# A change to a kernel

A Trainium2 kernel in raw Bass. Each change is traced through the code before it is run; then its result is given, and at the end why.

## The inputs

From the reference program:

~~~python
D_MODEL = 1024
BATCH = 1
SEQ = 256
DEPTH = 1
HEAD_DIM = 64
POOL_WIDTH = D_MODEL // 4
POOL_WINDOWS = (2, 4, 8, 16)
POOL_GROUPS = len(POOL_WINDOWS)
POOL_GROUP_DIM = POOL_WIDTH // POOL_GROUPS
ATTN_WIDTH = D_MODEL - POOL_WIDTH
ATTN_HEADS = ATTN_WIDTH // HEAD_DIM
DILATION_CFG = ((128, 1), (512, 4), (2048, 16))
N_DIL = len(DILATION_CFG)
HEADS_PER_DIL = ATTN_HEADS // N_DIL
ATTN_OUT_WIDTH = HEADS_PER_DIL * HEAD_DIM
IN_PROJ_WIDTH = POOL_WIDTH + 3 * ATTN_WIDTH
OUT_PROJ_WIDTH = POOL_WIDTH + ATTN_OUT_WIDTH
ROT_DIM = HEAD_DIM // 4
ROPE_THETA = 500000.0
D_FF = 11 * D_MODEL // 4
CONV_WIDTH = 3
BLOCK = 128
NORM_EPS = 1e-6
N_MOD = 6
DEPTH_2 = 2
ROPE_THETA_2 = 10000.0
Q_BLOCK = 128
A_HEADS = 8
A_HEAD_DIM = 64
IDX_HEADS = 8
IDX_DIM = 64
DSA_TOPK_MAX = 256
B_HEADS = 8
B_HEAD_DIM = 64
MOBA_BLOCK = 256
MOBA_TOPK = 3
MOBA_Q_CHUNK = 16
EVEN_IN_COLS = int(sum(EVEN_COLS))
EVEN_SPLITS = tuple(int(c) for c in np.cumsum(EVEN_COLS)[:-1])
C_HEADS = 16
def setup_inputs(seed=0):
    out = dict(first_inputs(seed))
    for name, value in second_inputs(seed + 1).items():
        if name != "x":
            out[name + "_2"] = value
    return out
def setup_inputs(seed=0):
    import zlib
    import numpy as np
    out = dict(_drawn_inputs(seed))
    spreads = {}
    factors = {'b_pool': 3.189,
     'conv_b': 4.742,
     'attn_norm_2': 3.709,
     'ffn_norm_2': 8.0,
     'final_norm_2': 2.838,
     'mla_q_norm_2': 8.0,
     'mla_kv_norm_2': 8.0,
     'peer_w_q_2': 3.669,
     'peer_sub_keys_2': 3.68,
     'peer_u_2': 4.106,
     'peer_v_2': 3.675}
    for name, (base, spread) in spreads.items():
        noise = np.random.default_rng([zlib.crc32(name.encode()), seed]).standard_normal(out[name].shape)
        drawn = base * np.exp(spread * noise) if base else spread * noise
        out[name] = __import__('jax').numpy.asarray(drawn.astype(out[name].dtype))
    for name, factor in factors.items():
        out[name] = (out[name] * factor).astype(out[name].dtype)
    return out
~~~

## The kernel

This version passes the check below. Parts that the changes do not touch are left out, as marked.

~~~python
import numpy as np
import concourse.bass as bass
from concourse import mybir
from contextlib import ExitStack
F32 = mybir.dt.float32
U32 = mybir.dt.uint32
I32 = mybir.dt.int32
ALU = mybir.AluOpType
ACT = mybir.ActivationFunctionType
AX = mybir.AxisListType
D = 1024
NEG = -1.0e30
LOW = -3.0e38
EPS = 1e-6
D_FF = 2816
NG = 11
NW = 4
ROW = 2 * D
LAG = 2
NB = 6
PACE = (296.0, 216.3, 243.3)
C_ID, C_MASK, C_FREQ, C_SGN, C_IOTA, C_END = 0, 128, 1152, 1264, 1376, 1392
PROJ = {
    "win": (D, [(512 * i, 512) for i in range(5)]),
    "hyi": (D, [(0, 512), (512, 128), (640, 512), (1152, 72), (1224, 512), (1736, 512), (2248, 512)]),
    "hyo": (D, [(0, 512), (512, 512)]),
    "mli": (D, [(0, 512), (512, 512), (1024, 32)]),
    "muq": (768, [(512 * i, 512) for i in range(3)]),
    "mkv": (256, [(512 * i, 512) for i in range(4)]),
# ... lines 30 to 35 stand in the diff
def by_vector(l, t, hd, j):
    return j % 2 == 1 and (hd < 4 and not ((l, t) == (0, 0) and hd < 2) or (l, t) == (1, 1))
ROUNDS = [(l, tile, hd) for l in range(2) for tile in range(2) for hd in range(8)]
def order():
    steps = []
    def put(*step):
        steps.append(step)
    def ada():
        for i in range(12):
            put("ada", i, 0)
            yield
            put("ada", i, 1)
            if i not in (0, 4, 8, 10):
                put("total", i - 1)
            if i in (9, 11):
                yield
            if i in (3, 7, 9, 11):
                put("total", i)
                for n in range({3: 0, 7: 6, 9: 8, 11: 10}[i], i + 1):
                    put("finish", n)
            elif i in (5, 6):
                put("finish", i - 1)
            yield
    def projection(name, tiles):
        K, cols = PROJ[name[0]]
        for c in range(len(cols)):
            for k0 in range(0, K // 128, 4):
                for t in tiles:
                    put("mm", name, tiles, c, k0, t)
                    yield 0.85 * min(4, K // 128 - k0)
            for t in tiles:
                put("evac", name, c, t)
    def attention(name, units, cost):
        for u in range(units + 2):
            if u < units:
                put("score", name, u)
            if 1 <= u <= units:
# ... lines 73 to 78 left out
    mods = ada()
    for _ in range(8):
# ... lines 81 to 84 left out
    win = projection(("win",), (0, 1))
    next(win)
    put("mod", "x1")
    put("angles")
    for n, _ in enumerate(win, 1):
# ... lines 90 to 94 left out
    for n, _ in enumerate(attention(("a1",), 8, 1.0)):
# ... lines 96 to 100 left out
    put("wout")
# ... lines 102 to 105 left out
    put("up", 0, 0)
# ... lines 107 to 109 left out
    for ch in range(11):
        put("up", ch, 1)
        if 1 <= ch <= 5:
            next(mods)
        if ch == 5:
            put("gfold")
    put("warm")
    for c in range(2):
        for k in range(22):
            put("down", 0, c, k)
# ... lines 120 to 125 left out
    def down_later():
        for c, ks in ((1, range(8, 22)), (1, range(8)), (0, range(22))):
            for k in ks:
                put("down", 1, c, k)
                yield
    later = down_later()
    for _ in range(14):
        next(later)
    def hybrid(t):
# ... lines 135 to 143 left out
        yield from projection(("hyi", t), (t,))
# ... lines 145 to 150 left out
        yield from projection(("hyo", t), (t,))
    def mla(t):
# ... lines 153 to 160 left out
        yield from projection(("mli", t), (t,))
        put("sq", f"m{t}q")
        put("sq", f"m{t}kv")
        yield 1.0
        put("norm", f"m{t}q")
        put("norm", f"m{t}kv")
        put("lin", t)
        yield from projection(("muq", t), (t,))
        yield from projection(("mkv", t), (t,))
# ... lines 170 to 174 left out
        yield from projection(("mlo", t), (t,))
    def choose(t, l):
# ... lines 177 to 184 left out
        put("keys", t, l)
        def pick(g):
            for part, units in enumerate((3.0, 3.0, 2.5, 2.5, 2.5, 2.5, 0.5)):
                put("pick", t, l, g, part)
                yield units
        picking = iter(())
        for g in range(4):
            for k0 in (0, 4):
                put("mm", ("wq", t, l), (t,), g, k0, t)
                yield 3.4
                for _, units in zip(range(4), picking):
                    yield units
# ... lines 197 to 200 left out
        else:
            left.append(picking)
# ... lines 203 to 205 left out
    for n in range(len(picks) + LAG):
        step = []
        if n < len(picks):
            if picks[n] == (1, 1, 1, 0):
                step.append(("hold",))
            step.append(("u", *picks[n]))
        if n >= LAG:
            step.append(("v", *picks[n - LAG]))
        experts.append(step)
    at = [0]
    def upto(n):
        while at[0] < min(n, len(experts)):
            steps.extend(experts[at[0]])
            at[0] += 1
    def together(until, total, *slow):
        first, spent = at[0], 0.0
        for gen in slow:
            for units in gen:
                spent += units or 1.0
# ... lines 225 to 227 left out
    for _ in hy:
        if steps[-1][0] in ("score", "turn", "value"):
            for _ in zip(range(2), later):
# ... lines 231 to 258 left out
def program(nc, a, out):
    ctx = ExitStack()
    with ctx:
        def sb(name, cols, dt=F32):
            return ctx.enter_context(nc.sbuf_tensor(name, [128, cols], dt))
# ... lines 264 to 267 left out
        xs = sb("xs", 2 * D)
        hs = sb("hs", 2 * D)
        hTs = sb("hTs", 8 * 256)
        late = sb("late", D)
        tabs = sb("tabs", 4 * 112)
        small = sb("small", 512)
        wring = sb("wring", NW * 2048)
        gring = sb("gring", NG * ROW)
# ... lines 276 to 284 left out
        w_landed = [sem(f"w_landed{i}") for i in range(NW + len(HELD))]
# ... lines 286 to 289 left out
            sem(n) for n in ("l_first", "l_cols", "l_x", "l_bias0", "l_bias1", "l_gains", "l_tabs", "l_pool", "l_late"))
        stored = sem("stored")
        w_read = sem("w_read")
        vec, ada_read, ms_done, h_ready, x_ready, roped, top_ready, angle, gains_free, ones_ready = (
            sem(n) for n in ("vec", "ada_read", "ms_done", "h_ready", "x_ready", "roped", "top_ready", "angle",
                             "gains_free", "ones_ready"))
        gate_in, chosen, dotted, weighted, y_added, row_added = (
            sem(n) for n in ("gate_in", "chosen", "dotted", "weighted", "y_added", "row_added"))
        sq_done, rt_done, exp_done, silu_exp, sin_done, ffn_act, gate_exp, act_done, diag_ready = (
            sem(n) for n in ("sq_done", "rt_done", "exp_done", "silu_exp", "sin_done", "ffn_act", "gate_exp",
                             "act_done", "diag_ready"))
        summed = sem("summed")
        held = sem("held")
        ident = consts[:, C_ID:C_ID + 128]
        def mask(g, t):
            return consts[:, C_MASK + 256 * g + 128 * (1 - t):C_MASK + 256 * g + 256]
        iota = consts[:, C_IOTA:C_IOTA + 16]
        freq = consts[:, C_FREQ:C_FREQ + 112]
        sgn = consts[:, C_SGN:C_SGN + 112]
        x = [xs[:, D * t:D * (t + 1)] for t in range(2)]
        h = [hs[:, D * t:D * (t + 1)] for t in range(2)]
        hT = hTs[:, :].rearrange("p (k s) -> p k s", k=8)
        norm_cols = small[:, 368:392]
        cc = tabs[:, 0:224].rearrange("p (t c) -> p t c", t=2)
        ss = tabs[:, 224:448].rearrange("p (t c) -> p t c", t=2)
# ... lines 315 to 320 stand in the diff
        vrow = [gring[:, ROW * i + D:ROW * (i + 1)] for i in range(NG)]
        gain = [gring[:, D * i:D * (i + 1)] for i in (9, 10, 11, 13)]
        cw = keep[:, 0:128]
        crow = keep[0:8, 128:256]
        cwT = keep[:, 256:344]
        cwT_and_norms = keep[:, 256:368]
        ones = keep[:, 384:512]
        cT8 = small[:, 0:8]
        cact = small[:, 12:20]
        mod = gring[:, 16 * D:22 * D]
        sh_m, sc_m, gt_m, sh_f, sc_f, gt_f = (mod[:, D * i:D * (i + 1)] for i in range(6))
        poolB = gring[:, 6 * D:8 * D].rearrange("p (s g t) -> p s g t", s=2, g=4)
        bp = gring[:, 8 * D:8 * D + 512]
        wp = gring[0:64, 8 * D + 512:8 * D + 768].rearrange("p (g c) -> p g c", g=4)
        accs = [gring[:, 12 * D + 512 * i:12 * D + 512 * i + 512] for i in range(2)]
        proj = keep[:, 1024:6144].rearrange("p (t c) -> p t c", t=2)
        cat = hs[:, 0:1024].rearrange("p (t c) -> p t c", t=2)
        mixT = hs[0:64, 1024:2048].rearrange("p (g t) -> p g t", g=4)
        qkT = work[:, 3072:6144].rearrange("p (b s) -> p b s", b=12)
        angb = work[:, 0:1120].rearrange("p (b t c) -> p b t c", b=5, t=2)
        ybuf = work[:, 3072:5120].rearrange("p (t c) -> p t c", t=2)
        gT = keep[:, 512:512 + 22 * 256].rearrange("p (j s) -> p j s", j=22)
        conv = [work[:, 1024 + 512 * i:1024 + 512 * (i + 1)] for i in range(4)]
        pj = work[:, 3072:5632]
# ... lines 345 to 365 left out
        norm_n = {s[1]: n for s, n in counted(("xnorm", "norm")).items() if s[0] == "norm"}
        h_n = {s[1]: n for n, s in enumerate((s for s in steps if s[0] == "mod" or (
            s[0] == "norm" and (s[1][0] in "hcm" or s[1][:3] == "fin"))), 1)}
        x_n = {s[1]: n for s, n in counted(("add",)).items()}
        unit_n = {s[1:]: n for s, n in counted(("score",)).items()}
        chosen_n = {s[1:4]: n for s, n in counted(("pick",)).items() if s[4] == 6}
        chosen_n = {key: n // 7 for key, n in chosen_n.items()}
        dot_n = {s[1:]: n for s, n in counted(("u",)).items()}
        picks = list(dot_n)
        sum_n = {s[1:]: n for n, s in enumerate((s for s in steps if s[0] == "v" and not by_vector(*s[1:])), 1)}
        add_n = {s[1:]: n for n, s in enumerate((s for s in steps if s[0] == "v" and by_vector(*s[1:])), 1)}
        first_sum, last_sum, last_add = set(), set(), {}
        for tile in ((0, 0), (0, 1), (1, 0), (1, 1)):
            sums = [key for key in sum_n if key[0:2] == tile]
            first_sum.add(sums[0])
            last_sum.add(sums[-1])
            last_add[tile] = ([sum_n[sums[-1]]], [n for key, n in add_n.items() if key[0:2] == tile])
        round_n = {r: n for n, r in enumerate(ROUNDS, 1)}
        last_of = [("v", l, t, 7, 15) for l, t in ((0, 0), (0, 1), (1, 0), (1, 1))]
        y_n = {(s[1], s[2]): n for n, s in enumerate(last_of, 1)}
        roped_n = {}
        for s in steps:
            if s[0] == "evac" and (s[1][0], s[2]) == ("win", 3) or s[0] == "mrope" or (
                    s[0] == "evac" and s[1][0] == "hyi" and s[2] < 6):
                roped_n[s] = len(roped_n) + 1
        loads = []
        for s in steps:
            if s[0] == "ada":
                loads.append((s, 1))
            elif s[0] == "mm" and s[5] == s[2][0]:
                loads.append((("mm", s[1], s[3], s[4]), 1))
            elif s[0] == "keys":
                loads.append((s, 1))
# ... lines 399 to 405 stand in the diff
        for n, key in enumerate(HELD):
            w_at[key] = (NW + n, 16)
        ringed = [load for load in loads if load[0] not in HELD]
        for n, (key, parts) in enumerate(ringed):
            tally[n % NW] += 16 * parts
            w_at[key] = (n % NW, tally[n % NW])
            w_before[key] = ringed[n - NW][0] if n >= NW else None
        use = {}
        w_free = {s: (ada_read, 2 * s[1] + s[2] + 1) for s, _ in loads if s[0] == "ada"}
        def norm_small(name):
            m = 2 if name == "x" else 1
            n = 0 if name == "x" else norm_n[name]
            at = 32 + 16 * (n % 8)
            return [small[:, at + m * i:at + m * (i + 1)] for i in range(8)]
        def unit_small(name, u):
            at = 160 + 8 * (unit_n[(name, u)] % 16)
            return small[:, at:at + 8]
        def unit(name, u):
            if name[0] == "a1":
                t, hh = u // 4, u % 4
                segs = []
                for g in range(3):
                    hd = 4 * g + hh
                    r = 64 * (hd % 2)
                    segs.append((qkT[r:r + 64, hd // 2, 128 * t:128 * t + 128], qkT[r:r + 64, 6 + hd // 2, :],
# ... lines 431 to 433 left out
            if name[0] == "ml":
                ob = work[:, 3072:4096]
                return t, [(mqT[:, u, :], mkT[0:96, u, :], lambda kt: mv[:, kt, 64 * u:64 * u + 64],
                            mask(3, t))], float(np.float32(96 ** -0.5)), ob[:, 64 * u:64 * u + 64]
# ... lines 438 to 458 left out
        def tensor_engine(eng):
# ... lines 460 to 473 left out
            def ready(key):
                b, n, _ = use[key]
                pe.wait_ge(emptied[b], n)
            def turn(key, srcs, who=None):
                for i0 in range(0, len(srcs), 4):
                    b, ps = take((*key, i0), who)
                    grp = srcs[i0:i0 + 4]
                    c = grp[0].shape[1]
# ... lines 482 to 488 left out
            def columns():
                pe.wait_ge(l_cols, 80)
                b, ps = take("cols", "vec")
# ... lines 492 to 496 left out
            def hturn(name, *_):
# ... lines 498 to 501 left out
            def lhs_of(name, t):
                cols = slice(128 * t, 128 * t + 128) if name[0] == "win" else slice(0, 128)
                if name[0] == "mkv":
                    return lambda k: hT[:, 6 + k, cols]
                return lambda k: hT[:, k, cols]
            def lhs_ready(name, t):
                key = {"win": ("hT", f"x{t}"), "hyi": ("hT", f"h{t}"), "mli": ("hT", f"m{t}"), "hyo": ("obT", "hy", t),
                       "mlo": ("obT", "ml", t), "muq": ("lin", t), "mkv": ("lin", t)}.get(name[0])
                if name[0] == "wq":
# ... lines 511 to 513 left out
            def mm(name, tiles, c, k0, t):
                K, cols = PROJ[name[0]]
                kt, n = K // 128, cols[c][1]
                nk = min(4, kt - k0)
                if k0 == 0 and t == tiles[0]:
                    for tl in tiles:
                        take(("mm", name, c, tl), "act" if name[0] == "wq" else "vec" if name[0] in (
                            "hyo", "mlo") or name[0] == "hyi" and c < 6 else None)
                b, n_full, _ = use[("mm", name, c, t)]
                ps = PS[:, 512 * b:512 * b + n]
                key = ("mm", name, c, k0)
                s, landed = w_at[key]
                pe.wait_ge(w_landed[s], landed)
                lhs_ready(name, t)
                lhs = lhs_of(name, t)
                for k in range(k0, k0 + nk):
                    ins = pe.e.matmul(ps, lhs(k), slot[s][:, k - k0, 0:n], start=(k == 0), stop=(k == kt - 1))
                if k0 + nk == kt:
# ... lines 532 to 538 left out
            def pool():
                pe.wait_ge(l_pool, 64)
                for t in range(2):
                    ready(("mm", ("win",), 0, t))
# ... lines 543 to 548 left out
                for t in range(2):
                    pe.wait_ge(roped, roped_n[("evac", ("win",), 3, t)])
# ... lines 551 to 559 left out
                for t in range(2):
                    for i0 in (0, 4, 8):
                        ready(("qk", t, i0))
                    for c in (3, 4):
                        ready(("mm", ("win",), c, t))
            def score(name, u):
                t, segs, _, _ = unit(name, u)
                if u == 0 and name[0] == "ml":
# ... lines 568 to 570 left out
                    for c in range(4):
                        ready(("mm", ("mkv", t), c, t))
                nk = 128 * (t + 1)
                for g, (q, k, _, _) in enumerate(segs):
                    b, ps = take(("score", name, u, g), "vec")
                    pe.e.matmul(ps[:, 0:nk], q, k[:, 0:nk], start=True, stop=True).then_inc(full[b], 1)
# ... lines 577 to 580 left out
            def value(name, u):
                t, segs, _, _ = unit(name, u)
# ... lines 583 to 586 left out
                if name[0] == "hy" and u == 0:
                    ready(("mm", ("hyi", t), 6, t))
# ... lines 589 to 598 left out
            def apart(key, lhs, kt, groups, banks):
                for t in range(2):
                    for c in groups:
                        b, ps = take((*key, t, c))
                        for k in range(kt):
                            load = ("wout", c, 0)
                            s, landed = w_at[load]
                            pe.wait_ge(w_landed[s], landed)
                            ins = pe.e.matmul(ps, lhs(k, t), slot[s][:, k % 4, :], start=(k == 0), stop=(k == kt - 1))
                            w_free[load] = (full[b], use[(*key, t, c)][1])
                        ins.then_inc(full[b], 1)
            def wout():
# ... lines 611 to 613 left out
            def down(t, c, k):
                if (t, c, k) == (0, 0, 0):
                    for ch in range(11):
                        ready(("uv", ch))
                if t == 0 and k == 0:
                    take(("dn", c), ("vec", "act")[c])
                load = ("down", c, k - k % 4)
                s, landed = w_at[load]
                pe.wait_ge(w_landed[s], landed)
                first, last = (0, 21) if t == 0 or c == 0 else (8, 7)
                ps = ybank[c] if t else PS[:, 512 * use[("dn", c)][0]:512 * use[("dn", c)][0] + 512]
                ins = pe.e.matmul(ps, gT[:, k, 128 * t:128 * t + 128], slot[s][:, k % 4, :], start=(k == first),
# ... lines 626 to 630 left out
                elif t and load not in HELD and k in (11, 15, 19, 21):
# ... lines 632 to 634 left out
            def up(ch, half):
                if half or ch == 0:
                    if half == 0 or ch:
                        take(("ug", ch), "vec")
                        take(("uv", ch), "vec")
                c0, n = ((0, 128) if half == 0 else (128, 128)) if ch == 0 else (0, 256)
                if ch == 0:
                    for _, i0 in h_groups(f"f{half}"):
                        ready(("hT", f"f{half}", i0))
                for key, off in ((("ug", ch), 0), (("uv", ch), 256)):
                    b, n_full, _ = use[key]
                    for j in range(2):
                        for k in range(8):
                            s, landed = w_at[("up", ch, k // 4)]
                            pe.wait_ge(w_landed[s], landed)
                            ins = pe.e.matmul(PS[:, 512 * b + 256 * j + c0:512 * b + 256 * j + c0 + n],
                                              slot[s][:, k % 4, off + 128 * j:off + 128 * j + 128], hT[:, k, c0:c0 + n],
                                              start=(k == 0), stop=(k == 7))
                    if half or ch:
                        ins.then_inc(full[b], 1)
                        for g in range(2):
                            w_free[("up", ch, g)] = (full[b], n_full)
            def hqk(t):
                taken[2] = 4
                pe.wait_ge(roped, roped_n[("evac", ("hyi", t), 5, t)])
                turn(("hq", t), [pj[:, 128 * i:128 * i + 128] for i in range(12)])
                turn(("hk", t), [pj[:, 1536 + 128 * i:1664 + 128 * i] for i in range(6)])
            def index(t):
                nk = 128 * (t + 1)
# ... lines 664 to 667 left out
                for g in range(8):
                    r = 64 * (g % 2)
                    b, ps = take(("index", t, g), "act")
                    pe.e.matmul(ps[:, 0:nk], hqT[r:r + 64, 4 + g // 2, :], kT6[r:r + 64, 1, 0:nk], start=True,
# ... lines 672 to 677 left out
            def linturn(t):
                pe.wait_ge(h_ready, h_n[f"m{t}kv"])
# ... lines 680 to 684 left out
            def keys(t, l):
                s, landed = w_at[("keys", t, l)]
                pe.wait_ge(w_landed[s], landed)
                kv = wring[:, 2048 * s:2048 * s + 2048].rearrange("p (b c) -> p b c", b=16)
                turn(("ky", t, l), [kv[:, i, :] for i in range(16)], "act")
                w_free[("keys", t, l)] = (full[use[("ky", t, l, 12)][0]], use[("ky", t, l, 12)][1])
            def qturn(t, l, g):
                ready(("mm", ("wq", t, l), g, t))
# ... lines 693 to 715 left out
            does = {"start": start, "columns": columns, "total": total, "mod": hturn, "hT": hturn, "mm": mm, "pool": pool, "score": score,
                    "turn": attturn, "value": value, "cat": catturn, "wout": wout, "up": up, "down": down, "hqk": hqk,
                    "index": index, "obT": obT, "lin": linturn, "mqk": mqk, "keys": keys, "qturn": qturn, "v": expert}
# ... lines 719 to 721 left out
        def emptying(lane, me, copy):
            def arrived(key):
                b, n, _ = use[key]
# ... lines 725 to 729 left out
            def there(key):
                b, n, _ = use[key]
                lane.wait_ge(emptied[b], n)
            def turned(key, n, dst, before=None):
                for i0 in range(0, n, 4):
                    if use[(*key, i0)][2] == me:
# ... lines 736 to 740 left out
                        freed((*key, i0), copy(d, ps[0:d.shape[0], 0:128 * m].rearrange("p (b q) -> p b q", q=128)))
            def hturn(name, *_):
# ... lines 743 to 745 left out
                cols = slice(128 * t, 128 * t + 128) if name[0] in "xf" else slice(0, 128)
                turned(("hT", name), 8, lambda i0, n: hT[:, i0:i0 + n, cols])
            def evac(name, c, t):
                key = ("mm", name, c, t)
                if use[key][2] != me or name[0] in ("hyo", "mlo") or name[0] == "hyi" and c < 6:
                    return
                c0, n = PROJ[name[0]][1][c]
                ps = arrived(key)[:, 0:n]
                if name[0] == "mkv":
# ... lines 755 to 759 left out
                if name[0] == "hyi":
                    freed(key, copy(valv[:, 0:4, t, :], ps.rearrange("p (b w) -> p b w", w=128)))
                    return
                dst = {"win": lambda: proj[:, t, c0:c0 + n], "mli": lambda: lin[:, c0:c0 + n],
                       "muq": lambda: qf[:, c0:c0 + n]}[name[0]]()
# ... lines 765 to 800 left out
        def norm_of(name):
            t = int(name[3] if name[:3] == "fin" else name[1])
            if name[0] in "yg":
                return t, ybuf[:, t, :], D, None, None, h[t]
            if name[0] == "f" and name[:3] != "fin":
                return t, x[t], D, None, None, h[t]
            if name[2:] == "q":
                return t, lin[:, 0:768], 768, None, lin[:, 0:768], h[t][:, 0:768]
            if name[2:] == "kv":
                return t, lin[:, 768:1024], 256, None, lin[:, 768:1024], h[t][:, 768:1024]
            return t, x[t], D, late[:, :] if name[0] in "cf" else None, h[t], h[t]
        def scalar_engine(eng):
            ac = Lane(eng)
            def copy(dst, src):
                return ac.e.activation(dst, src, ACT.Copy)
# ... lines 816 to 827 left out
            def rows_ready(name):
# ... lines 829 to 843 left out
                elif name[0] == "c":
                    for c in range(2):
                        there(("mm", (("hyo", "mlo")[int(name[2])], t), c, t))
                elif name[2:]:
                    for c in range(2):
                        there(("mm", ("mli", t), c, t))
                else:
                    ac.wait_ge(y_added, y_n[(0, t)])
            def norm(name):
                t, src, n, _, _, junk = norm_of(name)
# ... lines 854 to 859 left out
                else:
                    ac.e.activation(junk, src, ACT.Square, accum_out=c[0]).then_inc(sq_done, 1)
# ... lines 862 to 871 left out
            def score(name, u):
                t, segs, scale, _ = unit(name, u)
# ... lines 874 to 877 left out
            def up(ch, half):
                if half:
                    there(("ug", ch))
                    ac.e.activation(conv[ch % 4], conv[ch % 4], ACT.Gelu_apprx_tanh).then_inc(ffn_act, 1)
            def index(t):
                nk = 128 * (t + 1)
                for g in range(8):
                    q = work[:, 3584 + 256 * (g % 2):3584 + 256 * (g % 2) + nk]
# ... lines 886 to 888 left out
                    freed(("index", t, g), ac.e.activation(q, ps[:, 0:nk], ACT.Relu))
            def keys(t, l):
                turned(("ky", t, l), 16, lambda i0, n: kyT[:, i0:i0 + n, :])
            def qturn(t, l, g):
                key = ("mm", ("wq", t, l), g, t)
# ... lines 894 to 920 left out
            own = {"start": start, "xnorm": xnorm, "sq": norm, "angles": angles, "warm": warm, "score": score, "up": up,
                   "index": index, "keys": keys, "qturn": qturn, "pick": pick, "u": gate, "v": diagonal}
# ... lines 923 to 928 left out
        def vector_engine(eng):
# ... lines 930 to 952 left out
            def columns():
                ps = arrived("cols")
                done(e.tensor_copy(cwT, ps[:, 0:88]))
                freed("cols", e.tensor_copy(norm_cols, ps[:, 88:112]))
            def by_gain(key, at):
                for i0 in (0, 4):
                    ps = arrived((*key, i0))
                    freed((*key, i0), e.tensor_tensor(
                        hT[:, i0:i0 + 4, 0:128], ps.rearrange("p (b q) -> p b q", q=128),
                        norm_cols[:, at + i0:at + i0 + 4].unsqueeze(2).to_broadcast([128, 4, 128]), ALU.mult))
# ... lines 963 to 967 left out
            def ada(i, g):
                ac = accs[i % 2]
                s, landed = w_at[("ada", i, g)]
                ve.wait_ge(w_landed[s], landed)
# ... lines 972 to 975 left out
                for k in range(4 * g, 4 * g + 4):
                    if k == 0:
                        ins = e.tensor_scalar(ac, slot[s][:, 0, :], cact[:, 0:1], None, ALU.mult)
                    else:
                        ins = e.scalar_tensor_tensor(ac, slot[s][:, k % 4, :], cact[:, k:k + 1], ac, ALU.mult, ALU.add)
# ... lines 981 to 997 left out
            def xnorm():
                c = norm_small("x")
                ve.wait_ge(sq_done, 2)
                e.tensor_scalar(c[1], c[0], 1.0 / D, EPS, ALU.mult, ALU.add).then_inc(ms_done, 1)
# ... lines 1002 to 1020 left out
            def norm(name):
                t, src, n, g, dst, _ = norm_of(name)
# ... lines 1023 to 1031 left out
                if g is not None:
                    ve.wait_ge(l_late, 48 if name[0] == "f" else 16 * int(name[2]) + 16)
                    e.scalar_tensor_tensor(dst, src, c[7], g, ALU.mult, ALU.mult).then_inc(h_ready, 1)
                elif dst is not None:
                    e.tensor_scalar(dst, src, c[7], None, ALU.mult).then_inc(h_ready, 1)
            def add(name):
                t = int(name[1])
                gt = gt_m if name[0] == "y" else gt_f
                if name == "g1":
                    for c in range(2):
                        cols = slice(512 * c, 512 * c + 512)
                        ins = done(e.scalar_tensor_tensor(h[1][:, cols], ybank[c], norm_small(name)[7], gt[:, cols],
# ... lines 1044 to 1050 left out
            def angles():
# ... lines 1052 to 1056 left out
                P2 = 2.0 * np.pi
                C1 = 6.28125
                C2 = float(np.float32(np.round((P2 - C1) * 2 ** 22) / 2 ** 22))
                C3 = float(np.float32(P2 - C1 - C2))
                MG = 12582912.0
                PI = float(np.nextafter(np.float32(np.pi), np.float32(0)))
                ang, n1, r1, r2 = (angb[:, i, :, :] for i in range(4))
                for n, (shift, back) in enumerate(((0.0, 0.0), (0.25, float(np.float32(np.pi / 2)))), 1):
# ... lines 1065 to 1075 left out
            def rope(dst, src, t, which, heads, b1, b2):
# ... lines 1077 to 1083 left out
                done(e.tensor_tensor(va, src, c, ALU.mult))
                done(e.tensor_tensor(vb[:, :, 0:hw], src[:, :, hw:w], s0, ALU.mult))
                return (e.tensor_tensor(vb[:, :, hw:w], src[:, :, 0:hw], s1, ALU.mult),
                        lambda: e.tensor_tensor(dst, va, vb, ALU.add))
            TR16, TR64, TR32 = (0, 16), (16, 64), (80, 32)
            def evac(name, c, t):
                key = ("mm", name, c, t)
                if name[0] == "win" and c == 3:
                    for i in range(4):
                        there(("mm", name, i, t))
                    src = proj[:, t, 256:1792].rearrange("p (h w) -> p h w", w=64)[:, :, 0:16]
                    o = 1024 * t
                    last, total = rope(src, src, t, TR16, 24, work[:, o:o + 384], work[:, o + 512:o + 896])
# ... lines 1097 to 1099 left out
                elif name[0] in ("hyo", "mlo"):
# ... lines 1101 to 1103 left out
                elif name[0] == "hyi" and c < 6:
                    c0 = PROJ["hyi"][1][c][0]
                    at, w = SPOTS[c0]
# ... lines 1107 to 1109 left out
                    dst = pj[:, at:at + w]
                    last, total = rope(dst.rearrange("p (h w) -> p h w", w=64),
                                       ps[:, 0:w].rearrange("p (h w) -> p h w", w=64), t, TR64, w // 64, r1, r2)
                    if c0 == 512:
                        done(last)
                        read = freed(key, e.tensor_copy(val(t, 8), ps[:, 64:128]))
                    elif c0 == 1152:
# ... lines 1117 to 1122 left out
                    if w == 64:
                        ve.wait_ge(*done(total()))
                        e.tensor_copy(pj[:, at + 64:at + 128], dst).then_inc(roped, 1)
# ... lines 1126 to 1131 left out
                    ve.wait_ge(*freed(("py", t), e.tensor_tensor(cat[:, t, 0:256], ps[:, 0:256], bp[:, 0:256], ALU.add)))
                    done(e.tensor_tensor(cat[:, t, 0:256], cat[:, t, 0:256], bp[:, 256:512], ALU.mult))
            def score(name, u):
                t, segs, scale, _ = unit(name, u)
                nk = 128 * (t + 1)
                buf, back = unit_bufs(name, u)[0:2]
                s = unit_small(name, u)
                if name[0] == "hy" and u < 8:
                    sc = work[:, 3072:3072 + nk]
# ... lines 1141 to 1144 left out
                if name[0] == "hy" and u == 8:
                    sc = work[:, 3072:3072 + nk]
                    sel = work[:, 3328:3328 + nk]
# ... lines 1148 to 1153 left out
                for g, (_, _, _, m) in enumerate(segs):
                    ps = arrived(("score", name, u, g))
                    last = freed(("score", name, u, g), e.tensor_tensor_reduce(
                        buf[:, nk * g:nk * g + nk], ps[:, 0:nk], m[:, 0:nk], 1.0, LOW, ALU.add, ALU.max, s[:, g:g + 1]))
# ... lines 1158 to 1167 left out
            def value(name, u):
                t, _, _, dst = unit(name, u)
# ... lines 1170 to 1180 left out
            def up(ch, half):
                if not half:
                    return
                acc_ = conv[ch % 4]
                gate_ps = arrived(("ug", ch))
                for j in range(2):
                    jj = 2 * ch + j
# ... lines 1188 to 1195 left out
                    if j:
                        freed(("ug", ch), ins)
                    else:
                        done(ins)
                ps = arrived(("uv", ch))
                ve.wait_ge(ffn_act, ch + 1)
                freed(("uv", ch), e.tensor_tensor(gT[:, 2 * ch:2 * ch + 2, :],
# ... lines 1203 to 1210 left out
            def index(t):
                nk = 128 * (t + 1)
                sc = work[:, 3072:3072 + nk]
                for g in range(8):
                    q = work[:, 3584 + 256 * (g % 2):3584 + 256 * (g % 2) + nk]
# ... lines 1216 to 1222 left out
                wsc = float(np.float32(8 ** -0.5 * 64 ** -0.5))
                done(e.scalar_tensor_tensor(sc, sc, wsc, mask(3, t), ALU.mult, ALU.add))
            def mrope_key(t):
                there(("mm", ("mli", t), 2, t))
                kr = lin[:, 1024:1056].unsqueeze(1)
                ve.wait_ge(h_ready, h_n[f"m{t}kv"])
# ... lines 1229 to 1232 left out
            def mrope(t):
                for c in range(3):
                    there(("mm", ("muq", t), c, t))
                for c in range(4):
                    there(("mm", ("mkv", t), c, t))
# ... lines 1238 to 1331 left out
            def hold():
                ve.wait_ge(h_ready, h_n["c11"])
                for b in range(2, 6):
                    ve.wait_ge(emptied[b], max(n for bank, n, _ in use.values() if bank == b))
# ... lines 1336 to 1349 left out
                    ve.wait_ge(weighted, dot_n[(l, t, hd, j)])
                    if n > 1:
                        ve.wait_ge(row_added, n - 1)
                    in_x = (l, t) != (1, 1)
                    e.scalar_tensor_tensor(x[t] if in_x or (hd, j) == (7, 15) else vbank, vrow[i % NG], acts[:, c:c + 1],
                                           x[t] if in_x or (hd, j) == (0, 1) else vbank, ALU.mult,
                                           ALU.add).then_inc(row_added, 1)
                if (hd, j) == (7, 15):
                    sums, adds = last_add[(l, t)]
                    ve.wait_ge(row_added, adds[-1])
                    ve.wait_ge(summed, sums[-1])
                    for n in range(2):
                        xn = x[t][:, 512 * n:512 * n + 512]
                        ins = e.tensor_tensor(xn, ybank[n], xn, ALU.add)
                    ins.then_inc(y_added, 1)
            own = {"start": start, "ada": ada, "finish": finish, "xnorm": xnorm, "xscale": xscale, "norm": norm, "add": add,
                   "angles": angles, "score": score, "value": value, "fold": fold, "up": up, "gfold": gfold,
                   "index": index, "mrope": mrope, "hold": hold, "u": dot, "v": expert, "pick": pick}
            first = {"mod": modulate, "turn": attturn, "lin": mrope_key}
            own.update({"columns": columns, "hTe": hturn_gain, "lin": linturn})
            after = {"evac": evac, "pool": pool}
            for s in steps:
                for part in (first, does, own, after):
                    if s[0] in part:
# ... lines 1374 to 1386 stand in the diff
            def start():
                group(l_first, (crow, a["c"].rearrange("o (r c) -> (o r) c", c=128)), (ident, a["consts"][:, 0:128]))
                group(l_cols, (cw[0:66, :], a["conv_w"][0].rearrange("t (j c) -> (t j) c", c=128)),
                      (cw[66:88, :], a["conv_b"].rearrange("o (j c) -> (o j) c", c=128)),
                      (cw[88:104, :], a["attn_norm_2"].rearrange("o (j c) -> (o j) c", c=128)),
# ... lines 1392 to 1398 stand in the diff
                          (gain[0], a["g_pre_mix"][0].partition_broadcast(128)))
                if (i, g) == (4, 1):
                    group(l_bias1, (mod[:, 2048:4096], a["b_ada"][0, 2048:4096].partition_broadcast(128)))
                if (i, g) == (8, 1):
                    group(l_gains, (mod[:, 4096:6144], a["b_ada"][0, 4096:6144].partition_broadcast(128)),
                          *((gain[n], a[w][0].partition_broadcast(128)) for n, w in
                            ((1, "g_post_mix"), (2, "g_pre_ffn"), (3, "g_post_ffn"))))
            def xscale():
                group(l_tabs, (consts[:, 128:C_END], a["consts"][:, 128:C_END]), (ipos[:, :], a["pos"]))
            def poolload():
                group(l_pool, (gring[:, 6 * D:8 * D], a["pool_band"]),
                      (bp[:, 0:256], a["b_pool"][0].rearrange("g c -> (g c)").partition_broadcast(128)),
                      (bp[:, 256:512], a["pool_scale"][0].partition_broadcast(128)),
                      (wp, a["w_pool"][0].rearrange("g c d -> c g d")))
# ... lines 1413 to 1441 stand in the diff
                if name == "m0":
                    sp.wait_ge(h_ready, h_n["c10"])
                    group(l_late, (late[:, :], a["ffn_norm_2"][1].partition_broadcast(128)))
                if name == "fin0":
                    sp.wait_ge(h_ready, h_n["c11"])
                    group(l_late, (late[:, :], a["final_norm_2"].partition_broadcast(128)))
                if name[:3] == "fin":
                    t = int(name[3])
                    sp.wait_ge(h_ready, h_n[name])
                    sp.e.dma_start(out[0, 128 * t:128 * t + 128, :], h[t]).then_inc(stored, 16)
            does = {"start": start, "ada": ada, "xscale": xscale, "poolload": poolload, "mm": mm, "wout": wout, "up": up,
                    "down": down, "keys": keys, "norm": norm}
            for s in steps:
                if s[0] in does:
                    does[s[0]](*s[1:])
            sp.wait_ge(stored, 32)
        def gpsimd_engine(eng):
            gp = Lane(eng)
            def gather(l, t, hd, j):
                i = dot_n[(l, t, hd, j)] - 1
                c = 128 * t + 16 * hd + j
                if i >= NG:
                    before = picks[i - NG]
                    if by_vector(*before):
# ... lines 1466 to 1473 left out
                gp.e.indirect_dma_start(out=gring[:, ROW * (i % NG):ROW * (i % NG + 1)], out_offset=None, in_=table,
# ... lines 1475 to 1485 left out
def shape_constants():
    c = np.zeros((128, C_END), np.float32)
    c[:, C_ID:C_ID + 128] = np.eye(128, dtype=np.float32)
    t = (128 * np.arange(2)[None, :, None] + np.arange(128)[:, None, None])
    s = np.arange(256)[None, None, :]
    d = t - s
    m = np.zeros((128, 4, 2, 256), np.float32)
    for g, ok in enumerate(((d >= 0) & (d <= 128), (d >= 0) & (d % 4 == 0), (d >= 0) & (d % 16 == 0), d >= 0)):
        m[:, g] = np.where(ok, 0.0, NEG)
    c[:, C_MASK:C_MASK + 1024] = m[:, :, 1].reshape(128, 1024)
    f8 = np.float32(500000.0) ** (-np.arange(0, 16, 2, dtype=np.float32) / np.float32(16))
    f32_ = np.float32(1) / (np.float32(10000.0) ** (np.arange(0, 64, 2, dtype=np.float32) / np.float32(64)))
    f16 = np.float32(1) / (np.float32(10000.0) ** (np.arange(0, 32, 2, dtype=np.float32) / np.float32(32)))
    c[:, C_FREQ:C_FREQ + 112] = np.concatenate([f8, f8, f32_, f32_, f16, f16])
    c[:, C_SGN:C_SGN + 112] = np.concatenate([v * np.ones(n) for n in (8, 32, 16) for v in (-1, 1)])
    c[:, C_IOTA:C_IOTA + 16] = np.arange(16)
    tt, sx = np.arange(256)[None, :], np.arange(256)[:, None]
    band = np.zeros((256, 4, 256), np.float32)
    for g, w in enumerate((2, 4, 8, 16)):
        inside = (sx <= tt) & (sx > tt - w)
        band[:, g] = inside / np.minimum(tt + 1, w) - (sx == tt)
    band = band.reshape(2, 128, 4, 256).transpose(1, 0, 2, 3).reshape(128, 2048)
    return {"consts": c, "pool_band": np.ascontiguousarray(band)}
_INS = ["x", "c", "positions", "w_ada", "b_ada", "g_pre_mix", "g_post_mix", "g_pre_ffn", "g_post_ffn", "w_in",
        "w_pool", "b_pool", "pool_scale", "w_out", "w_up", "conv_w", "conv_b", "w_down", "positions_2",
        "attn_norm_2", "ffn_norm_2", "final_norm_2", "hyb_w_in_2", "hyb_w_out_2", "mla_w_in_2", "mla_q_norm_2",
        "mla_kv_norm_2", "mla_w_uq_2", "mla_w_ukv_2", "mla_w_out_2", "peer_w_q_2", "peer_sub_keys_2", "peer_u_2",
        "peer_v_2"]
def kernel(**inputs):
    import concourse.bacc as _bacc
    from concourse import mybir as _mybir
    from concourse.bass_utils import run_bass_kernel_spmd as _run
    nc = _bacc.Bacc("TRN2", target_bir_lowering=False, num_devices=1, dynamic_dma_scratch_size=8192)
# ... lines 1519 to 1524 stand in the diff
        v = np.ascontiguousarray(value)
        arrays[f"in_{name}_dram"] = v
        args[name] = nc.dram_tensor(f"in_{name}_dram", v.shape, _mybir.dt.from_np(v.dtype),
                                    kind="ExternalInput").ap()
    out = nc.dram_tensor("out_0_dram", (1, 256, 1024), _mybir.dt.float32, kind="ExternalOutput").ap()
    program(nc, args, out)
    r = _run(nc, [arrays], core_ids=[0])
    return r.results[0]["out_0_dram"]
~~~

## The check

Each version is built for the chip and then run in the instruction-level simulator with its race detector on. The run must end, and the outputs must be finite and agree with the reference within bounds. A version can fail by a data race, a semaphore race, a deadlock, NaN or inf, wrong values, a read of memory that it has not written, or a refusal by the build. The simulator fills memory that was never written with NaN and refuses most reads of bytes that still belong to an earlier tile.

## Change 1, to the kernel above

~~~diff
--- before.py
+++ after.py
@@ -30,6 +30,36 @@
     "mlo": (D, [(0, 512), (512, 512)]),
     "wq": (D, [(512 * i, 512) for i in range(4)]),
 }
+SOURCE = {"win": "w_in", "hyi": "hyb_w_in_2", "hyo": "hyb_w_out_2", "mli": "mla_w_in_2", "muq": "mla_w_uq_2",
+          "mkv": "mla_w_ukv_2", "mlo": "mla_w_out_2", "wq": "peer_w_q_2"}
+def unit_parts():
+    units = {"w_ada": [(("ada", i, g), 512 * g, 4, ((512 * i, 512),)) for i in range(12) for g in range(2)],
+             "w_out": [(("wout", c, 0), 0, 4, ((512 * c, 512),)) for c in range(2)],
+             "w_up": [(("up", ch, g), 512 * g, 4, ((256 * ch, 256), (D_FF + 256 * ch, 256)))
+                      for ch in range(11) for g in range(2)],
+             "w_down": [(("down", c, k), 128 * k, min(4, 22 - k), ((512 * c, 512),))
+                        for c in range(2) for k in range(0, 22, 4)]}
+    for short, w in SOURCE.items():
+        K, cols = PROJ[short]
+        units[w] = [((short, c, k0), 128 * k0, min(4, K // 128 - k0), (cols[c],))
+                    for c in range(len(cols)) for k0 in range(0, K // 128, 4)]
+    return units
+def unit_places():
+    places = {}
+    for w, units in unit_parts().items():
+        at = 0
+        for key, _, nk, parts in units:
+            n = sum(n for _, n in parts)
+            places[key] = (w, at, nk, n)
+            at += 128 * nk * n
+    return places
+def unit_rows(w, name):
+    flat = []
+    for _, r0, nk, parts in unit_parts()[name]:
+        cols = np.concatenate([w[:, r0:r0 + 128 * nk, c0:c0 + n] for c0, n in parts], 2)
+        cols = cols.reshape(w.shape[0], nk, 128, -1).transpose(0, 2, 1, 3)
+        flat.append(cols.reshape(w.shape[0], -1))
+    return np.concatenate(flat, 1)
 HELD = {("down", 0, 0): 0, ("down", 0, 4): 2, ("down", 0, 8): 6, ("down", 0, 12): 8, ("down", 0, 16): 10,
         ("down", 0, 20): 4, ("down", 1, 0): 12, ("down", 1, 4): 14}
 SPOTS = {0: (0, 512), 512: (1536, 64), 640: (512, 512), 1152: (1664, 64), 1224: (1024, 512), 1736: (1792, 512)}
@@ -315,6 +345,8 @@
         hbank, vbank = PS[:, 1024:2048], PS[:, 2048:3072]
         ybank = [PS[:, 512 * i:512 * (i + 1)] for i in (6, 7)]
         slot = [wring[:, 2048 * i:2048 * (i + 1)].rearrange("p (k n) -> p k n", n=512) for i in range(NW)]
+        flat = [wring[:, 2048 * i:2048 * (i + 1)] for i in range(NW)]
+        flat += [gring[:, D * i:D * i + (1024 if key[2] == 20 else 2048)] for key, i in HELD.items()]
         slot += [gring[:, D * i:D * i + (1024 if key[2] == 20 else 2048)].rearrange("p (k n) -> p k n", n=512)
                  for key, i in HELD.items()]
         urow = [gring[:, ROW * i:ROW * i + D] for i in range(NG)]
@@ -399,7 +431,7 @@
             elif s[0] == "wout":
                 loads += [(("wout", c, 0), 1) for c in range(2)]
             elif s[0] == "up" and (s[1], s[2]) != (0, 1):
-                loads += [(("up", s[1], g), 2) for g in range(2)]
+                loads += [(("up", s[1], g), 1) for g in range(2)]
             elif s[0] == "down" and s[1] == 0 and s[3] % 4 == 0:
                 loads.append((("down", s[2], s[3]), 1))
         w_at, w_before, tally = {}, {}, [0] * NW
@@ -1374,13 +1406,18 @@
                         part[s[0]](*s[1:])
         def sync_engine(eng):
             sp = Lane(eng)
-            def weights(key, parts):
+            places = unit_places()
+            def weights(key, unit, l=0):
                 s, _ = w_at[key]
                 if w_before.get(key):
                     sp.wait_ge(*w_free[w_before[key]])
-                for col, w, r0, nk, c0, n in parts:
-                    src = w[r0:r0 + 128 * nk, c0:c0 + n].rearrange("(k p) n -> p k n", p=128)
-                    sp.e.dma_start(slot[s][:, 0:nk, col:col + n], src).then_inc(w_landed[s], 16)
+                w, at, nk, n = places[unit]
+                src = a[w][l, at:at + 128 * nk * n].rearrange("(p c) -> p c", p=128)
+                if n == 512:
+                    sp.e.dma_start(flat[s][:, 0:nk * n], src).then_inc(w_landed[s], 16)
+                else:
+                    sp.e.dma_start(slot[s][:, 0:nk, 0:n],
+                                   src.rearrange("p (k n) -> p k n", n=n)).then_inc(w_landed[s], 16)
             def group(landed, *pairs):
                 for dst, src in pairs:
                     sp.e.dma_start(dst, src).then_inc(landed, 16)
@@ -1392,7 +1429,7 @@
                       (cw[104:110, :], a["mla_q_norm_2"].rearrange("o (j c) -> (o j) c", c=128)),
                       (cw[110:112, :], a["mla_kv_norm_2"].rearrange("o (j c) -> (o j) c", c=128)))
             def ada(i, g):
-                weights(("ada", i, g), [(0, a["w_ada"][0], 512 * g, 4, 512 * i, 512)])
+                weights(("ada", i, g), ("ada", i, g))
                 if (i, g) == (3, 1):
                     group(l_x, (x[0], a["x"][0, 0:128, :]), (x[1], a["x"][0, 128:256, :]))
                     group(l_bias0, (mod[:, 0:2048], a["b_ada"][0, 0:2048].partition_broadcast(128)),
@@ -1413,29 +1450,25 @@
             def mm(name, tiles, c, k0, t):
                 if t != tiles[0]:
                     return
-                K, cols = PROJ[name[0]]
-                w = {"win": "w_in", "hyi": "hyb_w_in_2", "hyo": "hyb_w_out_2", "mli": "mla_w_in_2",
-                     "muq": "mla_w_uq_2", "mkv": "mla_w_ukv_2", "mlo": "mla_w_out_2", "wq": "peer_w_q_2"}[name[0]]
                 l = name[2] if name[0] == "wq" else 0
-                weights(("mm", name, c, k0), [(0, a[w][l], 128 * k0, min(4, K // 128 - k0), *cols[c])])
+                weights(("mm", name, c, k0), (name[0], c, k0), l)
             def wout():
                 for c in range(2):
-                    weights(("wout", c, 0), [(0, a["w_out"][0], 0, 4, 512 * c, 512)])
+                    weights(("wout", c, 0), ("wout", c, 0))
             def up(ch, half):
                 if (ch, half) != (0, 1):
                     for g in range(2):
-                        weights(("up", ch, g), [(0, a["w_up"][0], 512 * g, 4, 256 * ch, 256),
-                                                (256, a["w_up"][0], 512 * g, 4, D_FF + 256 * ch, 256)])
+                        weights(("up", ch, g), ("up", ch, g))
             def down(t, c, k):
                 if t == 0 and k % 4 == 0:
                     if ("down", c, k) in HELD:
                         sp.wait_ge(gains_free, 1)
-                    weights(("down", c, k), [(0, a["w_down"][0], 128 * k, min(4, 22 - k), 512 * c, 512)])
+                    weights(("down", c, k), ("down", c, k))
             def keys(t, l):
                 s, _ = w_at[("keys", t, l)]
                 sp.wait_ge(*w_free[w_before[("keys", t, l)]])
                 kv = wring[:, 2048 * s:2048 * s + 2048].rearrange("p (b c) -> p b c", b=16)
-                sp.e.dma_start(kv, a["peer_sub_keys_2"][l].rearrange("h t n c -> n (h t) c")).then_inc(w_landed[s], 16)
+                sp.e.dma_start(kv, a["peer_sub_keys_2"][l]).then_inc(w_landed[s], 16)
             def norm(name):
                 if name == "h0":
                     group(l_late, (late[:, :], a["ffn_norm_2"][0].partition_broadcast(128)))
@@ -1519,6 +1552,10 @@
     arrays, args = {}, {}
     given = {n: inputs[n] for n in _INS if n[:9] != "positions" and n[:6] not in ("peer_u", "peer_v")}
     given["peer_uv"] = np.concatenate([inputs["peer_u_2"], inputs["peer_v_2"]], -1)
+    for w in unit_parts():
+        given[w] = unit_rows(given[w], w)
+    keys = given["peer_sub_keys_2"]
+    given["peer_sub_keys_2"] = keys.transpose(0, 3, 1, 2, 4).reshape(keys.shape[0], 128, 16, 128)
     given["pos"] = np.concatenate([np.asarray(inputs[n]).reshape(2, 128).T for n in ("positions", "positions_2")], 1)
     given.update(shape_constants())
     for name, value in given.items():
~~~

### Trace

1. The diff, hunk by hunk.
 - New host helpers: `SOURCE`, `unit_parts`, `unit_places`, `unit_rows`. They cut each weight into units and give each an offset in a flat row.
 - New list `flat`: two-dimensional views of the `wring` slots and of the `HELD` regions in `gring`.
 - `loads`: an `up` load now counts 1 part instead of 2, so `tally` rises by 16 instead of 32.
 - `weights(key, unit, l)`: one DMA per unit, into `flat[s]` if n is 512, else into `slot[s][:, 0:nk, 0:n]`.
 - Callers `ada`, `mm`, `wout`, `up`, `down` pass unit keys; `keys` loads without the rearrange.
 - `kernel`: rewrites the weights with `unit_rows` and transposes `peer_sub_keys_2`.

2. Does the host layout match what the DMA reads? `unit_rows` takes `w[:, r0:r0 + 128 * nk, c0:c0 + n]`, giving [L, 128·nk, n]. It reshapes to (L, nk, 128, n) and transposes by (0, 2, 1, 3) to (L, 128, nk, n). Flattened, element (p, k, c) sits at p·nk·n + k·n + c. The device reads `a[w][l, at:at + 128 * nk * n].rearrange("(p c) -> p c", p=128)`, so partition p gets nk·n values in (k, c) order. The old source was `"(k p) n -> p k n"`: row 128k + p lands at (p, k). The reshape splits the row in the same way, so each value keeps its place.

3. Offsets. `at += 128 * nk * n` walks the units in the list order that `unit_rows` concatenates, and `at = 0` restarts for each weight.
 - `w_ada`: unit (0,0) at 0; (0,1) at 128·4·512 = 262144; the last, (11,1), is index 23 and starts at 6029312. It ends at 6291456 = 1024·6144, the array's exact size.
 - `hyi`: widths 512, 128, 512, 72, 512, 512, 512, two k0 units each. Column 0 takes 2·262144 = 524288, so ("hyi", 1, 0) starts there with length 128·4·128 = 65536. The last ends at 1024·2760, the sum of the widths.
 - `muq`: K = 768, 6 blocks, k0 = 0 with nk 4 and k0 = 4 with nk 2. The device uses the stored `nk`, so no run is too long.
 - `mkv`: K = 256, one unit per column group with nk 2.
 - `w_down`: k = 0, 4, …, 20; nk is 4 five times and then min(4, 2) = 2; 22·128 = 2816 rows.
 - `w_out`: 256 + 256 = 512 input rows, nk 4, two column halves.

4. Do unit keys collide or go missing? The first elements are ada, wout, up, down and the eight PROJ names, all distinct. `mm` passes `(name[0], c, k0)`; k0 comes from `range(0, K // 128, 4)` in `projection` and from (0, 4) for `wq` with g = 0..3. All exist in `places`. `unit_parts` names only weights that `_INS` and the filter leave in `given`: `peer_w_q_2` starts with "peer_w" and is kept.

5. Layer index. `wq` passes `l = name[2]`, 0 or 1. `unit_rows` keeps `w.shape[0]` as the first axis, so row l is layer l's flat data. The others use 0, as `a[w][0]` did.

6. The destination. `slot[s]` is `p (k n)` with n = 512 over the same range as `flat[s]`, so element (k, c) is flat column 512k + c. For n = 512, `flat[s][:, 0:nk * n]` with nk = 4 covers all 2048 columns; with nk = 2 it covers 1024. For the held unit ("down", 0, 20) the view is 1024 wide and nk·n = 1024, exact. `flat` grows by `HELD.items()` in the same order as `slot`, and `w_at[key] = (NW + n, 16)` enumerates the same dictionary. For n = 72, 128 or 32 the DMA writes `slot[s][:, 0:nk, 0:n]` from [128, nk, n], which is what the matmul reads with `slot[s][:, k - k0, 0:n]`. Shapes agree.

7. The `up` unit: parts (256·ch, 256) and (D_FF + 256·ch, 256) are concatenated along axis 2. Gate columns fill 0..255 and value columns 256..511. The matmul reads `slot[s][:, k % 4, off + 128 * j:...]` with `off` 0 or 256, so both halves are found. At ch = 10 the columns are 2560..2815 and 5376..5631, within 5632.

8. Could the `w_landed` counts drift? `w_at` for an `up` load now adds 16·1, and `weights` issues exactly one DMA with `then_inc(w_landed[s], 16)`. If slot 2 stands at V before it, the wait is V + 16 and the increment brings V + 16. Every other kind was one part and one DMA already. The slot rotation is `n % NW` over loads, which `parts` does not affect, so `w_before` is unchanged.

9. Could one wait be met by pieces of two DMAs? The Trainium skill warns, on DMA semaphores, that two transfers in flight on one semaphore can fill each other's count. Here each ring slot has its own semaphore, and the next load into it runs only after `sp.wait_ge(*w_free[w_before[key]])`, an increment of a consumer that had waited for the earlier landing. For `up` that is `w_free[("up", ch, g)] = (full[b], n_full)`, recorded after matmuls that each waited on `w_landed`. There is now one DMA in flight per slot instead of two. Held slots are loaded once.

10. Were any waits removed? `down` keeps `sp.wait_ge(gains_free, 1)` before held loads, and `keys` keeps its wait on `w_free`. The ring wait stands before the DMA in `weights`. None is lost, so faster loads cannot run over a live slot.

11. Keys. The old source was `h t n c -> n (h t) c` on layer l. The host does `transpose(0, 3, 1, 2, 4)`, giving (l, n, h, t, c), then reshapes to (l, 128, 16, 128) with h outside t. `a["peer_sub_keys_2"][l]` is [128, 16, 128] and `kv` is [128, 16, 128]. Element order is identical.

12. Is each DMA legal? The issuer is SP, no dtype changes, the SBUF partition is dim 0, and the last dims are contiguous. The largest run is 2048 fp32 = 8 KiB per partition, as in the `pool_band` load. The outer dim is 128, so 16 engines serve it, far below 65,535 descriptors each. No SBUF is added, since `flat` is only views.

13. Names. In `unit_places`, `sum(n for _, n in parts)` scopes its own n. `keys` in `kernel` is a local of that function, apart from the engine's `keys`. A second binding of `flat` could stand in the omitted lines after `pj`; nothing printed shows one. Nor does any printed line read the reshaped weights apart from `weights`.

14. Weighing. The riskiest new access is the held partial unit and the narrow `hyi`/`mli` units, where stride and size differ from 512. The 1024-wide `flat` entry and the `else` branch with `slot[s][:, 0:nk, 0:n]` close them. The semaphore change is closed by one DMA against one part. No fault is found, and the version is expected to pass.

Verdict before the run: it passes the check (chance of passing: 95 in 100).

### Result

The version passed the check. It also gave the right result on a Trainium2 chip.

## Why change 1 passed

A near version deadlocked:

~~~text
DeadlockException: Deadlock detected!
simulate(): machine quiescent with 59 timeline(s) still parked — deadlock:
  core 0 I-12576: parked on SemWait { wait: SyncWait { sync_type: semaphore, id: 124, ant_name: Some("late_down"), wait_mode: sem_ge_imm, wait_value: Some(1), wait_reg: None }, receive_overhead_ns: 8 }
  core 0 I-14723: parked on SemWait { wait: SyncWait { sync_type: semaphore, id: 101, ant_name: Some("full1"), wait_mode: sem_ge_imm, wait_value: Some(16), wait_reg: None }, receive_overhead_ns: 0 }
[cut]
~~~

From that version to this one:

~~~diff
--- before.py
+++ after.py
@@ -432,5 +432,5 @@
                 loads += [(("wout", c, 0), 1) for c in range(2)]
             elif s[0] == "up" and (s[1], s[2]) != (0, 1):
-                loads += [(("up", s[1], g), 2) for g in range(2)]
+                loads += [(("up", s[1], g), 1) for g in range(2)]
             elif s[0] == "down" and s[1] == 0 and s[3] % 4 == 0:
                 loads.append((("down", s[2], s[3]), 1))
~~~

The likeliest place to break was the landing count. `weights` now issues one DMA per unit with `then_inc(w_landed[s], 16)`, where an `up` load used to issue two. The tensor engine waits for the value kept in `w_at`, built by `tally[n % NW] += 16 * parts`. The line `loads += [(("up", s[1], g), 1) for g in range(2)]` makes both sides 16.

The near version differs only in keeping the 2. If a slot stood at V before its first `up` load, the matmul would wait for V + 32 while the DMA brings V + 16. The next load into that slot waits on `w_free`, a `full` increment that comes only after those matmuls, so nothing can supply the missing 16. The message shows a deadlock with waits parked on `full1` at 16 and `late_down` at 1. These are likely downstream of the stopped tensor engine; the printed part shows no `w_landed` wait, and the rest is cut. The rule, that in this weight ring a `w_landed` wait must equal what the DMAs issued into its slot up to and including that load add, comes from the code.

The data layout holds too: `unit_rows` and `unit_places` walk the same list, and (p, k, c) order matches the old `"(k p) n -> p k n"`.

The trace in hindsight. The forecast was right. Step 8 decided it, with V + 16 on both sides; step 9 adds that the ring reloads a slot only after its consumer. Steps 2, 3 and 11 close the layout, and their figures recount: 23 · 262144 = 6029312, and the `hyi` widths sum to 2760. Step 13 left open a second binding of `flat` in omitted lines; the passing run settles that nothing there breaks it. Step 9 took the `w_free` entries of other kinds of load partly from left-out lines. The right result on the chip agrees with step 12's reading of the DMAs as legal.

To carry over. When several DMAs that fill one buffer are merged into one, check that the table of awaited semaphore values drops by the same increments, and that the host packing and the device offsets walk one list in the same element order.
